# A change to a kernel

A Trainium2 kernel in raw Bass. Each change is traced through the code before it is run; then its result is given, and at the end why.

## The inputs

From the reference program:

~~~python
D_MODEL = 1024
BATCH = 1
SEQ = 1024
DEPTH = 1
N_META = 16
RWKV_HEADS = 8
HEAD_SIZE = 64
RWKV_WIDTH = RWKV_HEADS * HEAD_SIZE
CONV_GROUPS = 8
CONV_WIDTH = D_MODEL // 2
CONV_K = 3
DECAY_LORA = 64
AAA_LORA = 64
GATE_LORA = 128
N_EXPERTS = 32
TOP_K = 4
D_FF = D_MODEL
SWIGLU_ALPHA = 1.702
SWIGLU_LIMIT = 7.0
MOE_BLOCK = 128
NORM_EPS = 1e-5
LNX_EPS = 64e-5
IN_COLS = 3 * RWKV_WIDTH + 3 * CONV_WIDTH + 2 * D_MODEL
kernel_name = "hybrid_rwkv7_shortconv_moe_block"
_drawn_inputs = setup_inputs
def setup_inputs(seed: int = 0) -> dict:
    key = jax.random.key(seed)
    ks = iter(jax.random.split(key, 48))
    f32 = jnp.float32
    R, C, D = RWKV_WIDTH, CONV_WIDTH, D_MODEL
    def nrm(shape, scale):
        return scale * jax.random.normal(next(ks), shape, f32)
    def uni(shape):
        return jax.random.uniform(next(ks), shape, f32, 0.2, 0.8)
    n = jnp.arange(R, dtype=f32) / (R - 1)
    w0_base = (-6.5 + 5.0 * n ** 0.85)[None, :]
    return {
        "x": nrm((BATCH, SEQ, D), 1.0),
        "meta_tokens": nrm((N_META, D), 1.0),
        "ln1_g": 1.0 + nrm((DEPTH, D), 0.01),
        "w_in": nrm((DEPTH, D, IN_COLS), D ** -0.5),
        "mu_r": uni((DEPTH, R)),
        "mu_k": uni((DEPTH, R)),
        "mu_v": uni((DEPTH, R)),
        "mu_w": uni((DEPTH, D)),
        "mu_a": uni((DEPTH, D)),
        "mu_g": uni((DEPTH, D)),
        "w0": w0_base + nrm((DEPTH, R), 0.1),
        "w_w1": nrm((DEPTH, D, DECAY_LORA), D ** -0.5),
        "w_w2": nrm((DEPTH, DECAY_LORA, R), 0.1 * DECAY_LORA ** -0.5),
        "a0": nrm((DEPTH, R), 0.1),
        "w_a1": nrm((DEPTH, D, AAA_LORA), D ** -0.5),
        "w_a2": nrm((DEPTH, AAA_LORA, R), AAA_LORA ** -0.5),
        "w_g1": nrm((DEPTH, D, GATE_LORA), D ** -0.5),
        "w_g2": nrm((DEPTH, GATE_LORA, R), GATE_LORA ** -0.5),
        "k_k": 0.85 + nrm((DEPTH, R), 0.05),
        "k_a": 1.0 + nrm((DEPTH, R), 0.05),
        "r_k": nrm((DEPTH, R), 0.1),
        "lnx_g": 1.0 + nrm((DEPTH, R), 0.01),
        "lnx_b": nrm((DEPTH, R), 0.01),
        "w_o_rwkv": nrm((DEPTH, R, D), R ** -0.5),
        "conv_w": nrm((DEPTH, CONV_K, C), CONV_K ** -0.5),
        "w_o_conv": nrm((DEPTH, C, D), C ** -0.5),
        "w_o": nrm((DEPTH, D, D), D ** -0.5),
        "ln2_g": 1.0 + nrm((DEPTH, D), 0.01),
        "w_router": nrm((DEPTH, D, N_EXPERTS), D ** -0.5),
        "b_router": nrm((DEPTH, N_EXPERTS), 0.01),
        "w_e_gate": nrm((DEPTH, N_EXPERTS, D, D_FF), D ** -0.5),
        "b_e_gate": nrm((DEPTH, N_EXPERTS, D_FF), 0.01),
        "w_e_up": nrm((DEPTH, N_EXPERTS, D, D_FF), D ** -0.5),
        "b_e_up": nrm((DEPTH, N_EXPERTS, D_FF), 0.01),
        "w_e_down": nrm((DEPTH, N_EXPERTS, D_FF, D), D_FF ** -0.5),
        "b_e_down": nrm((DEPTH, N_EXPERTS, D), 0.01),
        "lnf_g": 1.0 + nrm((D,), 0.01),
    }
def setup_inputs(seed=0):
    import zlib
    import numpy as np
    out = dict(_drawn_inputs(seed))
    spreads = {}
    factors = {'mu_w': 8.0,
     'w_w1': 6.143,
     'w_w2': 4.264,
     'lnx_g': 13.944,
     'lnx_b': 13.353,
     'b_e_gate': 23.103,
     'b_e_up': 29.151,
     'b_e_down': 53.166,
     'lnf_g': 154.469,
     'ln2_g': 3.18,
     'b_router': 2.936}
    for name, (base, spread) in spreads.items():
        noise = np.random.default_rng([zlib.crc32(name.encode()), seed]).standard_normal(out[name].shape)
        drawn = base * np.exp(spread * noise) if base else spread * noise
        out[name] = jnp.asarray(drawn.astype(out[name].dtype))
    for name, factor in factors.items():
        out[name] = (out[name] * factor).astype(out[name].dtype)
    return out
~~~

## The kernel

This version passes the check below. Parts that the changes do not touch are left out, as marked.

~~~python
from contextlib import ExitStack
import concourse.bass as bass
from concourse import mybir
class Plan:
    def __init__(self, nc, at):
        self.nc, self.at = nc, at
    def __call__(self, name, shape, dt=mybir.dt.float32):
        size = 4
        for n in shape[1:]:
            size *= n
        t = self.nc.alloc_sbuf_tensor_at(name, shape, dt, offset=self.at)
        self.at += (size + 31) // 32 * 32
        return t[(slice(None),) * len(shape)]
def mixing_program(nc, ctx, a, bank, keep, shared):
    f32 = mybir.dt.float32
    f32r = mybir.dt.float32r
    u32 = mybir.dt.uint32
    ALU = mybir.AluOpType
    ACT = mybir.ActivationFunctionType
    AX = mybir.AxisListType
    D = 1024
    META = 16
    TOK = 1040
    NT = 10
    TP = TOK // NT
    KT = D // 128
    RW = 512
    NJ = RW // 128
    HS = 64
    NCH = 4
    CH = TOK // NCH
    NU = 2 * NT
    NB = NU // 4
    LEVELS = 7
    EPS = 1e-5
    LNX_EPS = 64e-5
    DECAY = 0.6065306597126334
    def sem(name):
        return ctx.enter_context(nc.semaphore(name))
    ident, eps_t, h_all, zero_out, wo_add = shared['ident'], shared['eps_t'], shared['h_all'], shared['zero_out'], shared['wo_add']
# ... lines 41 to 43 left out
    START = shared['start']
    wk = Plan(nc, START)
    AT = wk("AT", [TP, NU, 4, TP])
# ... lines 47 to 53 left out
    X = wk("X", [TP, NU, 128])
# ... lines 55 to 57 left out
    S = wk("S", [128, NT + 1, HS])
    U = Plan(nc, START + 4 * NU * 4 * TP)("U", [TP, NU, HS])
# ... lines 60 to 134 left out
    WO_EARLY = 6
# ... lines 136 to 145 left out
    def wo_raw(q):
        return wo_early[:, q, :] if q < WO_EARLY else wo_late[:, q - WO_EARLY, :]
    def wo_lo(q):
        return wo_early_lo[:, q, :] if q < WO_EARLY else wo_late_lo[:, q - WO_EARLY, :]
    shared.update(mT=mT, wo_hi=wo_hi, wo_raw=wo_raw, wo_lo=wo_lo, m_hi=m_hi, m_lo=m_lo, WO_EARLY=WO_EARLY,
                  after_hi=wk.at + 4 * KT * D, after_wo=wo.at, rt_end=early_at)
    VEC = {}
# ... lines 153 to 158 left out
    JV = {name: i for i, name in enumerate(('mu_r', 'mu_k', 'mu_v', 'w0', 'a0', 'k_k', 'k_a', 'r_k', 'lnx_g', 'lnx_b'))}
    def pj(name):
        return vj[:, JV[name]:JV[name] + 1]
    TA = 'bkav'
    Y_BANK = (0, 1, 7)
    PE_J = ([('z', c) for c in range(NCH)] + [('p', 'r', 0), ('p', 'r', 1)] + [('n', c) for c in range(NCH)]
# ... lines 165 to 167 left out
    STEPS = [(l, b) for l in range(1, LEVELS) for b in range(NB)]
# ... lines 169 to 180 left out
    ACT_J = ([('p', 'k', c) for c in range(NCH)] + [(x, c) for c in range(NCH) for x in 'za'] + ['sq', 'E1', 'E2', 'E0', ('p', 'r', 0), ('p', 'r', 1)]
# ... lines 182 to 186 left out
    DVE_J = (['k_d', 'k', 'kkr'] + [('cs', c) for c in range(NT)]
# ... lines 188 to 199 left out
    POOL_J = ['vj', 'w2', 'wg2', 'rows', 'cols'] + [(x, b) for b in range(NB) for x in ('M0', 'R0')]
    class Order:
        def __init__(self, sem, labels):
            self.sem, self.labels, self.next = sem, {x: i for i, x in enumerate(labels)}, 0
            assert len(self.labels) == len(labels)
        def done(self, eng, label, j, passed=None):
            eng.wait_ge(self.sem, j * len(self.labels) + self.labels[label] + 1)
            if passed is not None:
                eng.sem_inc(passed, 1)
        def mark(self, ins, label):
            assert self.labels[label] == self.next, label
            self.next = (self.next + 1) % len(self.labels)
            ins.then_inc(self.sem, 1)
# ... lines 213 to 257 left out
    def cols(w, c0, n=128):
        return w[:, bass.ds(c0, n)].rearrange("(k p) c -> p k c", p=128)
    def x_tile(t):
        if t == 0:
            return [((0, META), a['meta_tokens']), ((META, TP), a['x'][0:TP - META, :])]
        return [((0, TP), a['x'][TP * t - META:TP * (t + 1) - META, :])]
# ... lines 264 to 271 left out
        def load(i, c0):
            sp.dma_start(ring[:, i, :, :], cols(w_in, c0)).then_inc(ring_in[i], 16)
# ... lines 274 to 299 left out
        def load_gate(d, into, arrived, i):
            if i < 2:
                sp.dma_start(into[:, i, :, :], cols(w_in, d * 128 + 6 * RW + D * i)).then_inc(arrived[i], 16)
            else:
                sp.dma_start(into[:, 2, 0:4, :], cols(a['w_o_rwkv'], d * 128)).then_inc(arrived[2], 16)
                sp.dma_start(into[:, 2, 4:8, :], cols(a['w_o_conv'], d * 128)).then_inc(arrived[2], 16)
        def load_gates(d, into, arrived):
            for i in range(3):
                load_gate(d, into, arrived, i)
# ... lines 309 to 328 left out
        def step(ins):
            n[0] += 1
            ins.then_inc(pool_c, 1)
            pool.wait_ge(pool_c, n[0])
        def select(out, op, base, pattern, cm, fill):
            step(nc.gpsimd.affine_select(out=out, in_=out, compare_op=op, fill=fill, base=base, pattern=pattern,
                                         channel_multiplier=cm))
# ... lines 336 to 389 left out
    def evac_groups():
        return ((0, 4), (4, 8), (8, 10))
# ... lines 392 to 414 left out
            def project_out(x, c, bk):
                act_j.mark(nc.scalar.activation(pb[:, 'rkv'.index(x), 2 + CH * c:2 + CH * (c + 1)], bank[bk][:, 0:CH], ACT.Copy),
                           ('p', x, c))
# ... lines 418 to 481 left out
        def tokens_hi(c):
            nc.scalar.activation(xm_hi[:, :, CH * c:CH * (c + 1)], xnT[:, :, CH * c:CH * (c + 1)], ACT.Copy
                                 ).then_inc(xm_hi_done, 1)
        def weights_hi(i, arrived):
            act.wait_ge(ring_in[i], arrived)
            nc.scalar.activation(ring_hi[:, i, :, :], ring[:, i, :, :], ACT.Copy).then_inc(ring_hi_done, 1)
        def weights2_hi(i, arrived):
            act.wait_ge(ring2_in[i], arrived)
            nc.scalar.activation(ring2_hi[i][:, :, :], ring2[:, i, :, :], ACT.Copy).then_inc(ring2_hi_done, 1)
# ... lines 491 to 523 left out
    def on_vector(dve):
        def xnT_copy(t):
            dve.wait_ge(xnT_ps, t + 1)
            for h in range(2):
                nc.vector.tensor_tensor(xnT[:, 4 * h:4 * h + 4, TP * t:TP * (t + 1)],
                                        bank[2 * (t % 2) + h][:, 0:4 * TP].rearrange("p (k t) -> p k t", k=4),
                                        vec[:, VEC['ln1_g'] + 4 * h:VEC['ln1_g'] + 4 * h + 4].unsqueeze(2).to_broadcast(
                                            [128, 4, TP]), ALU.mult).then_inc(xnT_done, 1)
        nc.vector.memset(eps_t[:, :], EPS).then_inc(dve_c, 1)
        nc.vector.memset(zero, 0.0).then_inc(dve_c, 1)
        nc.vector.memset(epsx_t[:, :], LNX_EPS).then_inc(dve_c, 1)
# ... lines 535 to 563 left out
        def tt(label, out, a_, b_, op):
            dve_j.mark(nc.vector.tensor_tensor(out, a_, b_, op), label)
        def stt(label, out, in0, s, in1, op0, op1):
            dve_j.mark(nc.vector.scalar_tensor_tensor(out=out, in0=in0, scalar=s, in1=in1, op0=op0, op1=op1), label)
        def chunks(x):
            return x.rearrange("p (c t) -> p c t", t=TP)
# ... lines 570 to 572 left out
            def shift_mix(x, dst):
                i = 'rkv'.index(x)
                act_j.done(dve, ('p', x, NCH - 1), j)
                tt(x + '_d', dst[:, :], pb[:, i, 1:TOK + 1], pb[:, i, 2:TOK + 2], ALU.subtract)
                dve_j.done(dve, x + '_d', j)
                stt(x, dst[:, :], dst[:, :], pj('mu_' + x), pb[:, i, 2:TOK + 2], ALU.mult, ALU.add)
# ... lines 579 to 617 left out
            def transpose_blocks(l, b):
                if l == 0:
                    pool_j.done(dve, ('R0', b), j)
                else:
                    dve_j.done(dve, ('R', l, b), j)
                dve_j.mark(nc.vector.transpose(Tw[:, 4 * b:4 * b + 4, :].rearrange("p u n -> p (u n)"),
                                               Rw[:, 4 * b:4 * b + 4, :].rearrange("p u n -> p (u n)")), ('T', l, b))
# ... lines 625 to 695 left out
        def tokens_lo(c):
            dve.wait_ge(xm_hi_done, c + 1)
            t = slice(CH * c, CH * (c + 1))
            nc.vector.tensor_tensor(xm_lo[:, :, t], xnT[:, :, t], xm_hi[:, :, t].bitcast(f32), ALU.subtract
                                    ).then_inc(xm_lo_done, 1)
        def weights_lo(i, n):
            dve.wait_ge(ring_hi_done, n)
            nc.vector.tensor_tensor(ring_lo[:, i, :, :], ring[:, i, :, :], ring_hi[:, i, :, :].bitcast(f32), ALU.subtract
                                    ).then_inc(ring_lo_done, 1)
        def weights2_lo(i, n):
            dve.wait_ge(ring2_hi_done, n)
            nc.vector.tensor_tensor(ring2_lo[:, i, :, :], ring2[:, i, :, :], ring2_hi[i][:, :, :].bitcast(f32), ALU.subtract
                                    ).then_inc(ring2_lo_done, 1)
# ... lines 709 to 767 left out
        def mm(ps, lhsT, rhs, start=True, stop=True):
            return nc.tensor.matmul(ps, lhsT, rhs, start=start, stop=stop)
        def hp(h):
            return slice(HS * h, HS * (h + 1))
        def tp(c):
            return slice(TP * c, TP * (c + 1))
        def project_keys():
            for c in range(NCH):
                for k in range(KT):
                    ins = mm(bank[2 + c][:, 0:CH], ring[:, 1, k, :], xnT[:, k, CH * c:CH * (c + 1)], k == 0, k == KT - 1)
                ins.then_inc(k_ps, 1)
# ... lines 779 to 847 left out
            def transpose_r(l, b):
                if b >= 2:
                    act_j.done(pe, ('T', l, b - 2), j)
                for m in range(4):
                    ins = nc.tensor.transpose(bank[6 + b % 2][0:TP, TP * m:TP * (m + 1)], Rm[:, 4 * b + m, :], ident[0:TP, 0:TP])
                pe_j.mark(ins, ('X', l, b))
# ... lines 854 to 914 left out
            def y_at(c, h):
                g = min(c // 4, 2)
                return bank[Y_BANK[g]][hp(h), TP * (c - 4 * g):TP * (c - 4 * g + 1)]
# ... lines 918 to 960 left out
        def three(ps, w_hi, w_lo, t, start, stop):
            mm(ps, w_hi, xm_hi[:, t[0], t[1]], start, False)
            mm(ps, w_hi, xm_lo[:, t[0], t[1]], False, False)
            return mm(ps, w_lo, xm_hi[:, t[0], t[1]], False, stop)
# ... lines 965 to 1006 left out
def experts_program(nc, ctx, a, bank, shared, out):
# ... lines 1008 to 1010 left out
    ALU = mybir.AluOpType
    ACT = mybir.ActivationFunctionType
    AX = mybir.AxisListType
    D = 1024
    META = 16
    TOK = 1040
    NT = 10
    TP = TOK // NT
    KT = D // 128
    E = 32
    TOPK = 4
    LIMIT = 7.0
    ALPHA = 1.702
    EPS = 1e-5
    ROWS = 128
    OV = 32
    WIDE = ROWS + OV
    MAXR = shared['rounds']
    SLOTS = shared['slots']
    MAXQ = 96
    assert MAXR < MAXQ
    HK, HC = 4, 512
    NPIECE = 12
    NRING = 4
    NRAW = 6
    LEAD = 3
    ident, eps_t, h_all, zero_out, wo_add = shared['ident'], shared['eps_t'], shared['h_all'], shared['zero_out'], shared['wo_add']
# ... lines 1038 to 1040 left out
    def sem(name):
        return ctx.enter_context(nc.semaphore(name))
    gate_ps, up_ps, y_ps, ov_ps, tx_ps, ta_ps = bank[0], bank[1], bank[2:4], bank[4:6], bank[6], bank[7]
    mT, wo_hi, wo_raw, wo_lo, m_hi, m_lo = (shared[x] for x in ('mT', 'wo_hi', 'wo_raw', 'wo_lo', 'm_hi', 'm_lo'))
    WO_EARLY = shared['WO_EARLY']
    raw_at = shared['after_h']
    sb = Plan(nc, raw_at + (4 * KT * TOK + 31) // 32 * 32)
    table = sb("table", [1, MAXQ + 1], u32)
# ... lines 1049 to 1051 left out
    FT = (TOK - META) // 128
    h_fin = Plan(nc, shared['start'])("h_fin", [128, FT, D])
    fss = sb("fss", [128, FT])
    frs = sb("frs", [128, FT])
    dump = sb("dump_e", [128, 16])
    LAST_COUNTS = (TOK - 1) // ROWS
# ... lines 1058 to 1081 left out
    before = rt("before", [TP, NT + 1, E])
# ... lines 1083 to 1116 left out
    def raw_piece(j):
        s = j % NRAW
        return raw_first[:, s, :, :] if s < 4 else raw_rest[:, s - 4, :, :]
# ... lines 1120 to 1136 left out
    xo_rows = ex("xo_rows", [ROWS, D])
    bias_t = ex("bias_t", [128, D], f32r)
# ... lines 1139 to 1153 left out
    WO_SPLITS = {}
# ... lines 1155 to 1187 left out
    def sems(name, n):
        return [sem(f"{name}{i}") for i in range(n)]
# ... lines 1190 to 1210 left out
    pads_done = sem("pads_done")
# ... lines 1212 to 1224 left out
    X_WIDE = (7, 8, 9, 10)
    def x_bank(f, wide):
        return ov_ps[0] if f == 1 and not wide else tx_ps
    def piece_of(j):
        if j < 8:
            return (w_gate, w_up)[j // 2 % 2], j % 2, j // 4
        return w_down, (j - 8) // 2, j % 2
    def on_sync(sp):
# ... lines 1233 to 1246 left out
        n_wide = sp.value_load(starts[0:1, MAXQ:MAXQ + 1], min_val=1, max_val=E)
        rounds = sp.value_load(table[0:1, MAXQ:MAXQ + 1], min_val=2, max_val=MAXR - 1)
# ... lines 1249 to 1251 left out
        def load(e_reg, n, j, wide):
            if wide:
                sp.wait_ge(ov_used, n + 1 - NRAW)
            else:
                sp.wait_ge(lo_done, n + 1 - NRAW + NRING)
            sp.sem_inc(sp_passed, 1)
            load_now(e_reg, j)
        def load_now(e_reg, j):
            w, kh, ch = piece_of(j)
            sp.dma_start(raw_piece(j).rearrange("p k c -> p (k c)"),
                         w[bass.ds(e_reg, 1), kh, ch, :, :].rearrange("a p c -> (a p) c")).then_inc(raw_in[j % NRAW], 16)
        e0 = sp.value_load(table[0:1, 0:1], min_val=0, max_val=E - 1)
        sp.wait_ge(lo_done, NRING)
        for j in range(NRAW):
            if j == 2:
                sp.wait_ge(rows_in[0], 16)
            load_now(e0, j)
        for first, last, wide in ((0, n_wide, True), (n_wide, rounds, False)):
            with sp.Fori(first, last) as r:
                e = sp.value_load(table[0:1, bass.ds(r, 1)], min_val=0, max_val=E - 1)
                e_next = sp.value_load(table[0:1, bass.ds(r + 1, 1)], min_val=0, max_val=E - 1)
                for j in range(NRAW, NPIECE + NRAW):
                    load(e if j < NPIECE else e_next, r * NPIECE + j, j % NPIECE, wide)
        sp.dma_start(gf_b, lnf_g.partition_broadcast(128)).then_inc(gf_in, 16)
        sp.wait_ge(y_out[0], rounds * 16 + 16)
        sp.sem_inc(sp_passed, 1)
        sp.wait_ge(y_out[1], n_wide * 32 + 32)
        sp.sem_inc(sp_passed, 1)
        h_parts = h_d[META:TOK, :].rearrange("(p t) c -> p t c", t=FT)
# ... lines 1281 to 1287 left out
        for s in range(NRAW):
            sp.wait_ge(raw_in[s], rounds * (16 * NPIECE // NRAW) + 16)
            sp.sem_inc(sp_passed, 1)
    def on_gpsimd(pool):
# ... lines 1292 to 1319 left out
        rows = slot_d.rearrange("(n q s) a -> n q (s a)", q=99, s=ROWS)
        for n in range((E + 1) * SLOTS // ROWS // 99):
            pool.dma_start(rows[n], no_slot.rearrange("q s a -> q (s a)")).then_inc(no_slot_out, 16)
        pool.wait_ge(no_slot_out, 16 * ((E + 1) * SLOTS // ROWS // 99))
        for t in range(NT):
            pool.wait_ge(dest_done, t + 1)
            pool.wait_ge(gate_done, t + 1)
            for k in range(TOPK):
                a = t * TOPK + k
                nc.gpsimd.indirect_dma_start(out=slot_d, out_offset=bass.IndirectOffsetOnAxis(ap=dest[:, a:a + 1], axis=0),
                                             in_=tok_gate[:, a, :], in_offset=None).then_inc(scattered, 16)
        pool.wait_ge(table_done, 1)
        n_wide = pool.value_load(starts[0:1, MAXQ:MAXQ + 1], min_val=1, max_val=E)
        rounds = pool.value_load(table[0:1, MAXQ:MAXQ + 1], min_val=2, max_val=MAXR - 1)
        pool.wait_ge(scattered, 16 * NT * TOPK)
        pool.wait_ge(hn_out[0], 16 * (NT // 2))
        pool.wait_ge(hn_out[1], 16 * (NT // 2))
        def make_pads():
            nc.gpsimd.memset(xo_rows, 0.0).then_inc(pads_done, 1)
            nc.gpsimd.memset(bias_t.bitcast(f32), 0.0).then_inc(pads_done, 1)
            nc.gpsimd.iota(part_ov, pattern=[[4, 2]], base=0, channel_multiplier=0).then_inc(pads_done, 1)
            pool.wait_ge(pads_done, 3)
            for c in range(1, 4):
                nc.gpsimd.iota(part_ov[OV * c:OV * (c + 1), :], pattern=[[4, 2]], base=c, channel_multiplier=0).then_inc(pads_done, 1)
            pool.wait_ge(pads_done, 6)
            pool.dma_start(h_d[TOK:TOK + 64, :], xo_rows[OV:OV + 64, :]).then_inc(y_out[0], 16)
            for n in range(2):
                pool.dma_start(h_d[TOK + 64 + OV * n:TOK + 64 + OV * (n + 1), :], xo_rows[96:128, :]).then_inc(y_out[1], 16)
        def gather(r, wide):
            start = pool.value_load(starts[0:1, bass.ds(r, 1)], min_val=0, max_val=E * SLOTS)
            pool.dma_start(next_t, slot_d[bass.ds(start, ROWS), :]).then_inc(idx_in[0], 16)
            if wide:
                for c in range(4):
                    pool.dma_start(next_ov[OV * c:OV * (c + 1), :], slot_d[bass.ds(start + ROWS, OV), :]).then_inc(idx_in[1], 16)
            if isinstance(r, int) and r == 0:
                make_pads()
            pool.wait_ge(idx_in[0], r * 16 + 16)
            pool.sem_inc(pool_passed, 1)
            nc.gpsimd.indirect_dma_start(out=x_rows, out_offset=None, in_=hn_d,
                                         in_offset=bass.IndirectOffsetOnAxis(ap=next_t[:, 0:1], axis=0)).then_inc(rows_in[0], 16)
            if wide:
                pool.wait_ge(idx_in[1], r * 64 + 64)
                pool.sem_inc(pool_passed, 1)
                nc.gpsimd.indirect_dma_start(out=xo_rows[0:OV, :], out_offset=None, in_=hn_d,
                                             in_offset=bass.IndirectOffsetOnAxis(ap=next_ov[0:OV, 0:1], axis=0)
                                             ).then_inc(rows_in[1], 16)
        def get_biases(r):
            e = pool.value_load(table[0:1, bass.ds(r, 1)], min_val=0, max_val=E - 1)
            pool.dma_start(bias_t[0:6, :], bias_d[bass.ds(e, 1), :, :].rearrange("a n c -> (a n) c")).then_inc(bias_got, 16)
        h_parts = h_d.rearrange("t (m x) -> (t m) x", x=128)
        pool.wait_ge(bias_out, 96)
        gather(0, True)
        get_biases(0)
        pool.wait_ge(rows_in[0], 16)
        pool.wait_ge(rows_in[1], 16)
        nc.gpsimd.tensor_copy(mid_t, next_t).then_inc(mid_kept, 1)
        nc.gpsimd.tensor_copy(mid_ov, next_ov).then_inc(mid_kept, 1)
        pool.wait_ge(mid_kept, 2)
        pool.wait_ge(xT_ps[3], 1)
        gather(1, True)
        pool.wait_ge(h_out, 16 * NT)
        for first, last, wide in ((0, n_wide, True), (n_wide, rounds, False)):
            with pool.Fori(first, last) as r:
                pool.wait_ge(y_out[0], r * 16 + 16)
                pool.wait_ge(y_out[1], r * 32 + 32 if wide else n_wide * 32 + 32)
                pool.sem_inc(pool_passed, 1)
                nc.gpsimd.tensor_copy(slot_t, mid_t).then_inc(slot_kept, 1)
# ... lines 1387 to 1394 left out
                else:
                    pool.wait_ge(slot_kept, r + n_wide + 1)
                pool.wait_ge(rows_in[0], r * 16 + 32)
                pool.wait_ge(rows_in[1], r * 16 + 32 if wide else n_wide * 16 + 32)
                pool.sem_inc(pool_passed, 1)
                nc.gpsimd.tensor_copy(mid_t, next_t).then_inc(mid_kept, 1)
# ... lines 1401 to 1403 left out
                else:
                    pool.wait_ge(mid_kept, r + n_wide + 3)
                pool.sem_inc(pool_passed, 1)
                if wide:
# ... lines 1408 to 1422 left out
                if wide:
                    pool.wait_ge(y_read[1], r * 2 + 4)
                    pool.sem_inc(pool_passed, 1)
                    for n in range(2):
                        nc.gpsimd.indirect_dma_start(out=h_parts, out_offset=bass.IndirectOffsetOnAxis(ap=row_ov[:, n:n + 1], axis=0),
                                                     in_=yo_rows[:, n, :], in_offset=None, compute_op=ALU.add).then_inc(y_out[1], 16)
        pool.wait_ge(bias_got, rounds * 16 + 16)
        pool.wait_ge(rows_in[0], rounds * 16 + 32)
        pool.sem_inc(pool_passed, 1)
    def on_scalar(act):
        def gate_exp(u):
            act.wait_ge(gexp_in, u + 1)
            nc.scalar.activation(gates[:, u, :], gates[:, u, :], ACT.Exp).then_inc(gexp_done, 1)
        def split_m_hi(t):
            if t >= 2:
                act.wait_ge(wo_ps, 2 * (t - 1))
            nc.scalar.activation(m_hi[:, t % 2, :, :], mT[:, :, TP * t:TP * (t + 1)], ACT.Copy).then_inc(wo_m_hi_done, 1)
        def split_wo_hi(q):
            if q == 0:
                act.wait_ge(wo_in[0], 16)
            if q == WO_EARLY:
                act.wait_ge(wo_in[1], 16)
            if q == KT:
                act.wait_ge(wo_in[2], 16)
            nc.scalar.activation(wo_hi[:, q // KT, q % KT, :], wo_raw(q), ACT.Copy).then_inc(wo_m_hi_done, 1)
# ... lines 1448 to 1454 left out
        for t in range(NT + 1):
# ... lines 1456 to 1458 left out
                act.wait_ge(pool_const, 9)
                nc.scalar.activation(kind_row, kind_f, ACT.Copy).then_inc(kind_done, 1)
                nc.scalar.activation(kind_ov, kind_f[:, :, 0:OV], ACT.Copy).then_inc(kind_done, 1)
            if t >= 1:
                u = t - 1
                act.wait_ge(hnT_ps, u + 1)
                if u >= 2:
                    act.wait_ge(logit_ps, u - 1)
                for h in range(2):
                    nc.scalar.activation(hnT[:, u % 2, 4 * h:4 * h + 4, :],
                                         bank[4 + h][:, 0:4 * TP].rearrange("p (k t) -> p k t", k=4),
                                         ACT.Copy).then_inc(hnT_done, 1)
            if t < NT:
                act.wait_ge(wo_add, 2 * (t + 1))
                if t >= 1:
                    act.wait_ge(sq_done, t)
                nc.scalar.activation(junk, h_all[:, t, :], ACT.Square, accum_out=ss[:, t:t + 1]).then_inc(sq_done, 1)
                act.wait_ge(sq_done, t + 1)
                nc.scalar.activation(rstd[:, t:t + 1], ss[:, t:t + 1], ACT.Sqrt, bias=eps_t[0:TP, :], scale=1.0 / D
                                     ).then_inc(std_done, 1)
            if t + 2 < NT:
                split_m_hi(t + 2)
            if t >= 2:
                gate_exp(t - 2)
        gate_exp(NT - 1)
        act.wait_ge(table_done, 1)
        n_wide = act.value_load(starts[0:1, MAXQ:MAXQ + 1], min_val=1, max_val=E)
        rounds = act.value_load(table[0:1, MAXQ:MAXQ + 1], min_val=2, max_val=MAXR - 1)
        def split_hi(n, use, j):
            act.wait_ge(raw_in[j % NRAW], use)
            act.wait_ge(piece_used, n + 1)
            nc.scalar.activation(w_hi[:, j % NRING, :, :], raw_piece(j), ACT.Copy).then_inc(hi_done, 1)
        def x_hi_part(r, f, wide):
            act.wait_ge(xT_ps[f], r + 1)
            tx = x_bank(f, wide)[:, :].rearrange("p (k s) -> p k s", k=4)
            if f < 2:
                nc.scalar.activation(x_hi[:, 4 * f:4 * f + 4, :], tx, ACT.Copy).then_inc(xhi_done[f], 1)
            else:
                nc.scalar.activation(x_ov[:, 4 * (f - 2):4 * (f - 2) + 4, :], tx[:, :, 0:OV], ACT.Copy).then_inc(xov_done[f - 2], 1)
        def a_hi_part(r, h):
            act.wait_ge(aT_ps[0], r * 2 + h + 2)
            nc.scalar.activation(a_hi[:, 4 * h:4 * h + 4, :], ta_ps[:, :].rearrange("p (k s) -> p k s", k=4),
                                 ACT.Copy).then_inc(ahi_done, 1)
        def a_ov_part(r, h):
            act.wait_ge(aT_ps[1], r * 2 + h + 2)
            nc.scalar.activation(a_ov[:, 4 * h:4 * h + 4, :], ta_ps[:, 0:128].rearrange("p (c s) -> p c s", c=4),
                                 ACT.Copy).then_inc(aov_done, 1)
# ... lines 1506 to 1509 left out
        for j in range(2, NRING):
            split_hi(j, 16, j)
        for first, last, wide in ((0, n_wide, True), (n_wide, rounds, False)):
            with act.Fori(first, last) as r:
                for j in range(NPIECE):
# ... lines 1515 to 1520 left out
                    if j in (10, 11):
                        n = j - 10
                        if j == 10:
# ... lines 1524 to 1527 left out
                            else:
                                act.wait_ge(slot_kept, r + n_wide + 1)
                        act.wait_ge(piece_used, r * NPIECE + j + 1 + NRING)
                        nc.scalar.activation(y_rows[:, HC * n:HC * (n + 1)], y_ps[n][:, :], ACT.Copy,
                                             scale=slot_t[:, 1:2].bitcast(f32)).then_inc(y_read[0], 1)
                        if wide and j == 11:
                            act.wait_ge(ov_used, r * NPIECE + NPIECE)
                            for n in range(2):
                                nc.scalar.activation(yo_rows[:, n, :], ov_ps[n][:, 0:128], ACT.Copy,
                                                     scale=slot_ov[:, 1:2].bitcast(f32)).then_inc(y_read[1], 1)
                    if j in (1, 5):
# ... lines 1539 to 1542 left out
                        if wide:
                            act.wait_ge(gu_read[1], r * 4 + 2 * h + 3)
                            act.wait_ge(glu_done[1], r * 2 + h + 1)
                            nc.scalar.activation(s_ov, g_ov, ACT.Sigmoid, scale=ALPHA).then_inc(sig_done[1], 1)
                    if j == 4 and wide:
                        a_hi_part(r, 0)
                    if j == 5:
# ... lines 1550 to 1561 left out
        for t in range(FT):
# ... lines 1563 to 1567 left out
            act.wait_ge(fsq_done, t + 1)
            nc.scalar.activation(frs[:, t:t + 1], fss[:, t:t + 1], ACT.Sqrt, bias=eps_t[:, :], scale=1.0 / D
                                 ).then_inc(fstd_done, 1)
    def on_vector(dve):
        steps = [0]
        def link(ins):
            steps[0] += 1
            ins.then_inc(route, 1)
            dve.wait_ge(route, steps[0])
# ... lines 1577 to 1579 left out
        for i, (s, n) in enumerate(free):
            nc.vector.memset(dump[:, i:i + 1], 0.0).then_inc(s, n)
        def choose(u):
            dve.wait_ge(logit_ps, u + 1)
            nc.vector.tensor_tensor(lg[:, u % 2, :], bank[6 + u % 2][0:TP, 0:E], br_b, ALU.add).then_inc(lg_read, 1)
            dve.wait_ge(lg_read, u + 1)
            link(nc.vector.max(top_v[:, u, :], lg[:, u % 2, :]))
            link(nc.vector.max_index(top_i[:, u, :], top_v[:, u, :], lg[:, u % 2, :]))
            nc.vector.tensor_tensor(gates[:, u, :], top_v[:, u, 0:TOPK], top_v[:, u, 0:1].to_broadcast([TP, TOPK]),
                                    ALU.subtract).then_inc(gexp_in, 1)
            link(nc.vector.tensor_copy(top_f[:, u, :], top_i[:, u, 0:TOPK]))
            dve.wait_ge(pool_const, 6)
            link(nc.vector.tensor_tensor(onehot[:, u % 2, :, :], iota_e.unsqueeze(1).to_broadcast([TP, TOPK, E]),
                                         top_f[:, u, :].unsqueeze(2).to_broadcast([TP, TOPK, E]), ALU.is_equal))
            link(nc.vector.tensor_reduce(chosen[:, u, :], onehot[:, u % 2, :, :].rearrange("p k e -> p e k"), axis=AX.X, op=ALU.add))
            nc.vector.tensor_tensor(before[:, u + 1, :], before[:, u, :], chosen[:, u, :], ALU.add).then_inc(chosen_done, 1)
            dve.wait_ge(chosen_done, u + 1)
        def place(u):
            dve.wait_ge(rank_ps, u + 1)
            nc.vector.tensor_tensor(rank[:, u % 2, :], bank[6 + u % 2][0:TP, E:2 * E], first_slot, ALU.add).then_inc(rank_read, 1)
            dve.wait_ge(rank_read, u + 1)
            link(nc.vector.tensor_tensor(slot_at[:, u % 2, :, :], onehot[:, u % 2, :, :],
                                         rank[:, u % 2, :].unsqueeze(1).to_broadcast([TP, TOPK, E]), ALU.mult))
            link(nc.vector.tensor_reduce(dest_f[:, u, :], slot_at[:, u % 2, :, :], axis=AX.X, op=ALU.add))
            nc.vector.tensor_copy(dest[:, TOPK * u:TOPK * (u + 1)], dest_f[:, u, :]).then_inc(dest_done, 1)
            dve.wait_ge(gexp_done, u + 1)
            link(nc.vector.tensor_reduce(gsum[:, u:u + 1], gates[:, u, :], axis=AX.X, op=ALU.add))
            link(nc.vector.reciprocal(gsum[:, u:u + 1], gsum[:, u:u + 1]))
            dve.wait_ge(pool_const, 12)
            nc.vector.tensor_scalar(tok_gate[:, TOPK * u:TOPK * (u + 1), 1].bitcast(f32), gates[:, u, :], gsum[:, u:u + 1], None,
                                    ALU.mult).then_inc(gate_done, 1)
        def split_m_lo(t):
            dve.wait_ge(wo_m_hi_done, WO_SPLITS['m', t])
            nc.vector.tensor_tensor(m_lo[:, t % 2, :, :], mT[:, :, TP * t:TP * (t + 1)], m_hi[:, t % 2, :, :].bitcast(f32),
                                    ALU.subtract).then_inc(wo_m_lo_done, 1)
        def split_wo_lo(q):
            dve.wait_ge(wo_m_hi_done, WO_SPLITS['w', q])
            nc.vector.tensor_tensor(wo_lo(q), wo_raw(q), wo_hi[:, q // KT, q % KT, :].bitcast(f32), ALU.subtract
                                    ).then_inc(wo_m_lo_done, 1)
        split_m_lo(0)
        for q in range(KT):
            split_wo_lo(q)
        split_m_lo(1)
        for q in range(KT, 2 * KT):
            split_wo_lo(q)
        link(nc.vector.memset(before[:, 0, :], 0.0))
        for t in range(NT):
            if t % 2 == 0:
                dve.wait_ge(h_in[t // 2], 48 if t == 0 else 32)
            for n in range(2):
                dve.wait_ge(wo_ps, 2 * t + n + 1)
                nc.vector.tensor_tensor(h_all[:, t, 512 * n:512 * (n + 1)], bank[2 * (t % 2) + n][0:TP, :],
                                        h_all[:, t, 512 * n:512 * (n + 1)], ALU.add).then_inc(wo_add, 1)
            dve.wait_ge(std_done, t + 1)
            nc.vector.reciprocal(rstd[:, t:t + 1], rstd[:, t:t + 1]).then_inc(rstd_done, 1)
            dve.wait_ge(rstd_done, t + 1)
            if t == 0:
                dve.wait_ge(const_in, 48)
            if t >= 2:
                dve.wait_ge(hn_out[t % 2], 16 * (t // 2))
                dve.wait_ge(hnT_ps, t - 1)
            nc.vector.scalar_tensor_tensor(out=hn[:, t % 2, :], in0=h_all[:, t, :], scalar=rstd[:, t:t + 1], in1=g2_b,
                                           op0=ALU.mult, op1=ALU.mult).then_inc(hn_done, 1)
            if t + 2 < NT:
                split_m_lo(t + 2)
            if t >= 1:
                choose(t - 1)
            if t >= 2:
                place(t - 2)
            if t == 4:
                dve.wait_ge(bias_hi_done, 1)
                nc.vector.tensor_tensor(bias_lo, bias_rows, bias_hi.bitcast(f32), ALU.subtract).then_inc(bias_lo_done, 1)
        place(NT - 2)
        choose(NT - 1)
        place(NT - 1)
        dve.wait_ge(rank_ps, NT + 1)
        link(nc.vector.tensor_copy(cnt, bank[0][0:TP, 0:E]))
        link(nc.vector.tensor_tensor(passed, cnt.unsqueeze(2).to_broadcast([TP, E, LAST_COUNTS + 1]), marks, ALU.is_gt))
        link(nc.vector.tensor_reduce(full, passed, axis=AX.X, op=ALU.add))
        link(nc.vector.tensor_scalar(over, cnt, float(ROWS), None, ALU.is_gt))
        link(nc.vector.scalar_tensor_tensor(out=wides, in0=cnt, scalar=float(WIDE) + 0.5, in1=over, op0=ALU.is_lt, op1=ALU.mult))
# ... lines 1661 to 1683 left out
        nc.vector.tensor_scalar(q_out[:, 0:1], q_e, float(E - 1), None, ALU.min).then_inc(q_done, 1)
        link(nc.vector.tensor_copy(table[0:1, MAXQ:MAXQ + 1], total_f[0:1, :]))
        link(nc.vector.tensor_copy(starts[0:1, MAXQ:MAXQ + 1], n_wide_f[0:1, :]))
        dve.wait_ge(q_ps, 1)
        link(nc.vector.tensor_copy(table[0:1, 0:MAXQ], bank[2][0:1, 0:MAXQ]))
        nc.vector.tensor_copy(starts[0:1, 0:MAXQ], bank[3][0:1, 0:MAXQ]).then_inc(table_done, 1)
        dve.wait_ge(table_done, 1)
        n_wide = dve.value_load(starts[0:1, MAXQ:MAXQ + 1], min_val=1, max_val=E)
        rounds = dve.value_load(table[0:1, MAXQ:MAXQ + 1], min_val=2, max_val=MAXR - 1)
        def split_lo(n, j):
            dve.wait_ge(hi_done, n + 1)
            nc.vector.tensor_tensor(w_lo[:, j % NRING, :, :], raw_piece(j),
                                    w_hi[:, j % NRING, :, :].bitcast(f32), ALU.subtract).then_inc(lo_done, 1)
        def x_lo_part(r, f, wide):
            dve.wait_ge(xhi_done[f], r + 1)
            part = (slice(None), slice(4 * f, 4 * f + 4), slice(None))
            nc.vector.tensor_tensor(x_lo[part], x_bank(f, wide)[:, :].rearrange("p (k s) -> p k s", k=4), x_hi[part].bitcast(f32),
                                    ALU.subtract).then_inc(xlo_done[f], 1)
        def a_lo_part(r, h):
            dve.wait_ge(ahi_done, r * 2 + h + 1)
            part = (slice(None), slice(4 * h, 4 * h + 4), slice(None))
            nc.vector.tensor_tensor(a_lo[part], ta_ps[:, :].rearrange("p (k s) -> p k s", k=4), a_hi[part].bitcast(f32),
                                    ALU.subtract).then_inc(alo_done, 1)
# ... lines 1707 to 1710 left out
        for j in range(2, LEAD):
            split_lo(j, j)
        for first, last, wide in ((0, n_wide, True), (n_wide, rounds, False)):
            main = (gate_ps[:, :], up_ps[:, :], g_t, s_t, u_t)
            over_ = (ov_ps[0][:, 0:128], ov_ps[1][:, 0:128], g_ov, s_ov, u_ov)
            tiles = (main, over_) if wide else (main,)
            with dve.Fori(first, last) as r:
                for j in range(NPIECE):
# ... lines 1719 to 1725 left out
                    if j in (3, 7):
# ... lines 1727 to 1736 left out
                        for t, (gp, up, g, s, u) in enumerate(tiles):
                            dve.wait_ge(glu_mid[t], r * 2 + h + 1)
                            dve.wait_ge(sig_done[t], r * 2 + h + 1)
                            nc.vector.tensor_tensor(u, u, s, ALU.mult).then_inc(glu_done[t], 1)
                    if j == 6 and not wide:
                        a_lo_part(r, 0)
                    if j == 7 and wide:
                        x_lo_part(r + 1, 0, wide)
                    if j == 8:
# ... lines 1746 to 1748 left out
                    split_lo(r * NPIECE + j + LEAD, (j + LEAD) % NPIECE)
                    if j == 4 and wide:
                        a_lo_part(r, 0)
                    if j == 8 and not wide:
                        x_lo_part(r + 1, 0, wide)
        dve.wait_ge(gf_in, 16)
        def finish(t):
            dve.wait_ge(fstd_done, t + 1)
            nc.vector.reciprocal(frs[:, t:t + 1], frs[:, t:t + 1]).then_inc(frs_done, 1)
            dve.wait_ge(frs_done, t + 1)
            nc.vector.scalar_tensor_tensor(out=h_fin[:, t, :], in0=h_fin[:, t, :], scalar=frs[:, t:t + 1], in1=gf_b,
                                           op0=ALU.mult, op1=ALU.mult).then_inc(fin_done, 1)
        for t in range(FT):
            finish(t)
    def on_tensor(pe):
        def project_out(t, n):
            if n == 0:
                pe.wait_ge(wo_m_lo_done, WO_SPLITS['m', t])
            if t >= 2:
                pe.wait_ge(wo_add, 2 * (t - 2) + n + 1)
            ps = bank[2 * (t % 2) + n][0:TP, :]
            for k in range(KT):
                if t == 0:
                    pe.wait_ge(wo_m_lo_done, WO_SPLITS['w', KT * n + k])
                nc.tensor.matmul(ps, m_hi[:, t % 2, k, :], wo_hi[:, n, k, :], start=k == 0, stop=False)
                nc.tensor.matmul(ps, m_hi[:, t % 2, k, :], wo_lo(KT * n + k), start=False, stop=False)
                ins = nc.tensor.matmul(ps, m_lo[:, t % 2, k, :], wo_hi[:, n, k, :], start=False, stop=k == KT - 1)
            ins.then_inc(wo_ps, 1)
        pe.wait_ge(gate_mul, 3 * KT * 4 + 6)
        def rank_tile(u):
            pe.wait_ge(chosen_done, u + 1)
            if u == 0:
                pe.wait_ge(pool_const, 2)
                pe.wait_ge(dve_const, 1)
            if u >= 2:
                pe.wait_ge(rank_read, u - 1)
            ps = bank[6 + u % 2][0:TP, E:2 * E]
            nc.tensor.matmul(ps, tri, chosen[:, u, :], start=True, stop=False)
            nc.tensor.matmul(ps, ones[:, 0:TP], before[:, u, :], start=False, stop=True).then_inc(rank_ps, 1)
        for t in range(NT + 1):
            u = t - 1
            if t < NT:
                project_out(t, 0)
            if t >= 2:
                rank_tile(t - 2)
            if t >= 1:
                pe.wait_ge(hn_done, u + 1)
                if u >= 1:
                    pe.wait_ge(hnT_done, 2 * u)
                for k in range(KT):
                    ins = nc.tensor.transpose(bank[4 + k // 4][:, (k % 4) * TP:(k % 4 + 1) * TP],
                                              hn[:, u % 2, k * 128:(k + 1) * 128], ident[0:TP, 0:TP])
                ins.then_inc(hnT_ps, 1)
            if t < NT:
                project_out(t, 1)
            if t >= 1:
                if u == 0:
                    pe.wait_ge(const_in, 48)
                pe.wait_ge(hnT_done, 2 * (u + 1))
                if u >= 2:
                    pe.wait_ge(rank_read, u - 1)
                for k in range(KT):
                    ins = nc.tensor.matmul(bank[6 + u % 2][0:TP, 0:E], hnT[:, u % 2, k, :], wr_t[:, k, :],
                                           start=k == 0, stop=k == KT - 1)
                ins.then_inc(logit_ps, 1)
        rank_tile(NT - 1)
        pe.wait_ge(wo_add, 2 * NT)
        nc.tensor.matmul(bank[0][0:TP, 0:E], ones[:, 0:TP], before[:, NT, :], start=True, stop=True).then_inc(rank_ps, 1)
# ... lines 1817 to 1819 left out
        pe.wait_ge(table_done, 1)
        n_wide = pe.value_load(starts[0:1, MAXQ:MAXQ + 1], min_val=1, max_val=E)
        rounds = pe.value_load(table[0:1, MAXQ:MAXQ + 1], min_val=2, max_val=MAXR - 1)
        pe.wait_ge(kind_done, 1)
        def x_part(r, f, wide):
            pe.wait_ge(rows_in[f // 2], r * 16 + 16)
            if wide and f in (1, 2):
                pe.wait_ge(xlo_done[f - 1], r + 1)
            if f == 3:
                pe.wait_ge(xov_done[0], r + 1)
            for k in range(4):
                c = (4 * (f % 2) + k) * 128
                ins = nc.tensor.transpose(x_bank(f, wide)[:, k * 128:(k + 1) * 128], (x_rows, xo_rows)[f // 2][:, c:c + 128], ident[:, :])
            ins.then_inc(xT_ps[f], 1)
        def a_part(r, h, wide):
            pe.wait_ge(glu_done[0], r * 2 + h + 2)
            pe.wait_ge(alo_done, r * 2 + h + 1)
            if wide:
                pe.wait_ge(aov_done, r * 2 + h + 1)
            for k in range(4):
                ins = nc.tensor.transpose(ta_ps[:, k * 128:(k + 1) * 128], u_t[:, k * 128:(k + 1) * 128], ident[:, :])
            ins.then_inc(aT_ps[0], 1)
        def a_ov_part(r, h):
            pe.wait_ge(glu_done[1], r * 2 + h + 2)
            pe.wait_ge(alo_done, r * 2 + h + 2)
            nc.tensor.transpose(ta_ps[:, 0:128], u_ov, ident[:, :]).then_inc(aT_ps[1], 1)
        def products(ps, m_hi, m_lo, slot, k0, start, stop):
            for k in range(HK):
                hi, lo = m_hi[:, k0 + k, :], m_lo[:, k0 + k, :]
                nc.tensor.matmul(ps[:, :], hi, w_hi[:, slot, k, :], start=start and k == 0, stop=False)
                nc.tensor.matmul(ps[:, :], hi, w_lo[:, slot, k, :], start=False, stop=False)
                ins = nc.tensor.matmul(ps[:, :], lo, w_hi[:, slot, k, :], start=False, stop=stop and k == HK - 1)
            return ins
        def ov_products(ps, m, j, k0, start, stop):
            for k in range(HK):
                for c in range(4):
                    ins = nc.tensor.matmul(ps[OV * c:OV * (c + 1), 0:128], m[:, k0 + k, :], raw_piece(j)[:, k, 128 * c:128 * (c + 1)],
                                           start=start and k == 0, stop=stop and k == HK - 1)
            return ins
        def ov_bias(ps, kind, c0, start, stop):
            for c in range(4):
                ins = nc.tensor.matmul(ps[OV * c:OV * (c + 1), 0:128], kind_ov[:, kind, :],
                                       bias_t[:, c0 + 128 * c:c0 + 128 * (c + 1)].bitcast(f32), start=start, stop=stop)
            return ins
        for f in range(4):
            x_part(0, f, True)
        for first, last, wide in ((0, n_wide, True), (n_wide, rounds, False)):
            with pe.Fori(first, last) as r:
                for j in range(8):
# ... lines 1869 to 1928 left out
            if wide:
                pe.wait_ge(aov_done, n_wide * 2 + 1)
                pe.wait_ge(y_read[1], n_wide * 2 + 2)
                for f in range(2):
                    pe.wait_ge(xov_done[f], n_wide + 1)
                pe.sem_inc(pe_passed, 1)
    return on_sync, on_gpsimd, on_scalar, on_vector, on_tensor
def program(nc, a, out):
    f32 = mybir.dt.float32
    u32 = mybir.dt.uint32
    TOK, D, E, TOPK, ROWS = 1040, 1024, 32, 4, 128
    TP, NT = 104, 10
    MAXR = (TOK * TOPK + E * (ROWS - 1)) // ROWS + 2
    with ExitStack() as ctx:
        bank = [ctx.enter_context(nc.psum_tensor(f"bank{i}", [128, 512], f32)) for i in range(8)]
        hn_d = nc.dram_tensor("hn_d", (TOK + ROWS, D), f32).ap()
        h_d = nc.dram_tensor("h_d", (TOK + ROWS, D), f32).ap()
        slots = (TOK + ROWS - 1) // ROWS * ROWS
        slot_d = nc.dram_tensor("slot_d", ((E + 1) * slots, 2), u32).ap()
        bias_d = nc.dram_tensor("bias_d", (E, 6, D), f32).ap()
# ... lines 1949 to 1954 left out
        shared['zero_out'] = ctx.enter_context(nc.semaphore("zero_out"))
        for name in ("wo_add", "gate_mul"):
            shared[name] = ctx.enter_context(nc.semaphore(name))
        shared["h_in"] = [ctx.enter_context(nc.semaphore(f"h_in{n}")) for n in range(NT // 2)]
        shared["wo_in"] = [ctx.enter_context(nc.semaphore(f"wo_in{n}")) for n in range(3)]
# ... lines 1960 to 1967 left out
        def _(sp):
            for part in (mixing, experts):
                part[0](sp)
        @block.gpsimd
        def _(pool):
            for part in (mixing, experts):
                part[1](pool)
        @block.scalar
        def _(act):
            for part in (mixing, experts):
                part[2](act)
        @block.vector
        def _(dve):
            for part in (mixing, experts):
                part[3](dve)
        @block.tensor
        def _(pe):
            for part in (mixing, experts):
                part[4](pe)
_INS = ['x', 'meta_tokens', 'ln1_g', 'w_in', 'mu_r', 'mu_k', 'mu_v', 'mu_w', 'mu_a', 'mu_g', 'w0', 'w_w1', 'w_w2', 'a0', 'w_a1', 'w_a2',
        'w_g1', 'w_g2', 'k_k', 'k_a', 'r_k', 'lnx_g', 'lnx_b', 'w_o_rwkv', 'conv_w', 'w_o_conv', 'w_o', 'ln2_g', 'w_router', 'b_router',
        'w_e_gate', 'b_e_gate', 'w_e_up', 'b_e_up', 'w_e_down', 'b_e_down', 'lnf_g']
_VECTORS = ['mu_w', 'mu_a', 'mu_g', 'ln1_g', 'mu_r', 'mu_k', 'mu_v', 'w0', 'a0', 'k_k', 'k_a', 'r_k', 'lnx_g', 'lnx_b', 'conv_w']
def kernel(**inputs):
# ... lines 1992 to 1999 left out
    for name, x in laid_out.items():
# ... lines 2001 to 2004 left out
        ap = nc.dram_tensor(f"in_{name}", x.shape, _mybir.dt.from_np(x.dtype), kind="ExternalInput").ap()
        a[name] = ap if name in ('meta_tokens', 'lnf_g') else ap[0]
    out = nc.dram_tensor("out_0", (1024, 1024), _mybir.dt.float32, kind="ExternalOutput").ap()
# ... lines 2008 to 2011 left out
~~~

## The check

Each version is built for the chip and then run in the instruction-level simulator with its race detector on. The run must end, and the outputs must be finite and agree with the reference within bounds. A version can fail by a data race, a semaphore race, a deadlock, NaN or inf, wrong values, a read of memory that it has not written, or a refusal by the build. The simulator fills memory that was never written with NaN and refuses most reads of bytes that still belong to an earlier tile.

## Change 1, to the kernel above

~~~diff
--- before.py
+++ after.py
@@ -1329,14 +1329,10 @@
                 nc.gpsimd.indirect_dma_start(out=slot_d, out_offset=bass.IndirectOffsetOnAxis(ap=dest[:, a:a + 1], axis=0),
                                              in_=tok_gate[:, a, :], in_offset=None).then_inc(scattered, 16)
         pool.wait_ge(table_done, 1)
-        n_wide = pool.value_load(starts[0:1, MAXQ:MAXQ + 1], min_val=1, max_val=E)
-        rounds = pool.value_load(table[0:1, MAXQ:MAXQ + 1], min_val=2, max_val=MAXR - 1)
         pool.wait_ge(scattered, 16 * NT * TOPK)
         pool.wait_ge(hn_out[0], 16 * (NT // 2))
         pool.wait_ge(hn_out[1], 16 * (NT // 2))
         def make_pads():
-            nc.gpsimd.memset(xo_rows, 0.0).then_inc(pads_done, 1)
-            nc.gpsimd.memset(bias_t.bitcast(f32), 0.0).then_inc(pads_done, 1)
             nc.gpsimd.iota(part_ov, pattern=[[4, 2]], base=0, channel_multiplier=0).then_inc(pads_done, 1)
             pool.wait_ge(pads_done, 3)
             for c in range(1, 4):
@@ -1351,12 +1347,13 @@
             if wide:
                 for c in range(4):
                     pool.dma_start(next_ov[OV * c:OV * (c + 1), :], slot_d[bass.ds(start + ROWS, OV), :]).then_inc(idx_in[1], 16)
-            if isinstance(r, int) and r == 0:
-                make_pads()
             pool.wait_ge(idx_in[0], r * 16 + 16)
             pool.sem_inc(pool_passed, 1)
             nc.gpsimd.indirect_dma_start(out=x_rows, out_offset=None, in_=hn_d,
                                          in_offset=bass.IndirectOffsetOnAxis(ap=next_t[:, 0:1], axis=0)).then_inc(rows_in[0], 16)
+            if isinstance(r, int) and r == 0:
+                nc.gpsimd.memset(xo_rows, 0.0).then_inc(pads_done, 1)
+                pool.wait_ge(pads_done, 1)
             if wide:
                 pool.wait_ge(idx_in[1], r * 64 + 64)
                 pool.sem_inc(pool_passed, 1)
@@ -1369,7 +1366,12 @@
         h_parts = h_d.rearrange("t (m x) -> (t m) x", x=128)
         pool.wait_ge(bias_out, 96)
         gather(0, True)
+        nc.gpsimd.memset(bias_t.bitcast(f32), 0.0).then_inc(pads_done, 1)
+        pool.wait_ge(pads_done, 2)
         get_biases(0)
+        n_wide = pool.value_load(starts[0:1, MAXQ:MAXQ + 1], min_val=1, max_val=E)
+        rounds = pool.value_load(table[0:1, MAXQ:MAXQ + 1], min_val=2, max_val=MAXR - 1)
+        make_pads()
         pool.wait_ge(rows_in[0], 16)
         pool.wait_ge(rows_in[1], 16)
         nc.gpsimd.tensor_copy(mid_t, next_t).then_inc(mid_kept, 1)
@@ -1468,6 +1470,9 @@
                     nc.scalar.activation(hnT[:, u % 2, 4 * h:4 * h + 4, :],
                                          bank[4 + h][:, 0:4 * TP].rearrange("p (k t) -> p k t", k=4),
                                          ACT.Copy).then_inc(hnT_done, 1)
+            if 2 <= t < NT:
+                gate_exp(t - 2)
+                nc.scalar.activation(frs[:, 0:1], eps_t[:, :], ACT.Sqrt)
             if t < NT:
                 act.wait_ge(wo_add, 2 * (t + 1))
                 if t >= 1:
@@ -1478,8 +1483,8 @@
                                      ).then_inc(std_done, 1)
             if t + 2 < NT:
                 split_m_hi(t + 2)
-            if t >= 2:
-                gate_exp(t - 2)
+            if t == NT - 1:
+                gate_exp(NT - 2)
         gate_exp(NT - 1)
         act.wait_ge(table_done, 1)
         n_wide = act.value_load(starts[0:1, MAXQ:MAXQ + 1], min_val=1, max_val=E)
@@ -1630,6 +1635,10 @@
                 dve.wait_ge(wo_ps, 2 * t + n + 1)
                 nc.vector.tensor_tensor(h_all[:, t, 512 * n:512 * (n + 1)], bank[2 * (t % 2) + n][0:TP, :],
                                         h_all[:, t, 512 * n:512 * (n + 1)], ALU.add).then_inc(wo_add, 1)
+                if n == 0 and t >= 2:
+                    place(t - 2)
+            if t == NT - 1:
+                choose(t - 1)
             dve.wait_ge(std_done, t + 1)
             nc.vector.reciprocal(rstd[:, t:t + 1], rstd[:, t:t + 1]).then_inc(rstd_done, 1)
             dve.wait_ge(rstd_done, t + 1)
@@ -1642,10 +1651,8 @@
                                            op0=ALU.mult, op1=ALU.mult).then_inc(hn_done, 1)
             if t + 2 < NT:
                 split_m_lo(t + 2)
-            if t >= 1:
+            if 1 <= t < NT - 1:
                 choose(t - 1)
-            if t >= 2:
-                place(t - 2)
             if t == 4:
                 dve.wait_ge(bias_hi_done, 1)
                 nc.vector.tensor_tensor(bias_lo, bias_rows, bias_hi.bitcast(f32), ALU.subtract).then_inc(bias_lo_done, 1)
@@ -1789,7 +1796,7 @@
             u = t - 1
             if t < NT:
                 project_out(t, 0)
-            if t >= 2:
+            if 2 <= t < NT:
                 rank_tile(t - 2)
             if t >= 1:
                 pe.wait_ge(hn_done, u + 1)
@@ -1799,6 +1806,8 @@
                     ins = nc.tensor.transpose(bank[4 + k // 4][:, (k % 4) * TP:(k % 4 + 1) * TP],
                                               hn[:, u % 2, k * 128:(k + 1) * 128], ident[0:TP, 0:TP])
                 ins.then_inc(hnT_ps, 1)
+            if t == NT:
+                rank_tile(NT - 2)
             if t < NT:
                 project_out(t, 1)
             if t >= 1:
~~~

### Trace

1. The hunks, in order.
 a. Pool: the `n_wide` and `rounds` loads move after `get_biases(0)`, and the memsets of `xo_rows` and `bias_t` leave `make_pads` (`pads_done`).
 b. `gather(0)`: the `xo_rows` memset and `wait_ge(pads_done, 1)` now follow the `x_rows` gather.
 c. Pool after `gather(0)`: `bias_t` memset, wait 2, `get_biases(0)`, the loads, `make_pads()`.
 d. ACT: for t 2..9, `gate_exp(t-2)` comes before the `wo_add` wait, plus an unsignalled Sqrt `eps_t` -> `frs[:, 0:1]`.
 e. ACT: `gate_exp(8)` at the end of t=9.
 f. DVE: `place(t-2)` sits between the two h adds, and `choose(8)` before the `std_done` wait of t=9.
 g. DVE: the old `choose` and `place` sites shrink.
 h. PE: at t=10, `rank_tile(8)` moves behind the transposes of u=9.

2. Count of `pads_done`. The `xo_rows` memset gives 1 (wait 1), the `bias_t` memset gives 2 (wait 2), the first iota gives 3 (wait 3), and three iotas give 6 (wait 6). Each increment is waited before the next group, so every printed threshold has one meaning.

3. Can the gather into `xo_rows[0:OV]` overtake the memset? `pool.wait_ge(pads_done, 1)` stands before that gather is issued. PE reads all 128 rows after `rows_in[1]` reaches 16, which follows the gather and so the memset. The pad DMAs read rows 32..127 while the gather writes rows 0..31, which are disjoint. `x_rows` is a different tensor from the one the memset writes.

4. Bias rows. `bias_t` is zeroed, wait 2 holds, then `get_biases(0)` writes rows 0..5 with `bias_got`. The memset still stands after the `scattered`, `hn_out` and `bias_out` waits, so any earlier owner ordered by those remains ordered.

5. Moved register loads. `table_done` is still waited first. `gather(0, True)` and `make_pads` use neither `n_wide` nor `rounds`; the first printed use is the Fori. `gather(0)` loads `starts` itself. The pad DMAs still supply `y_out[0]`=16 and `y_out[1]`=32 before the round loop waits r*16+16 and r*32+32. No engine feeds Pool something that depends on the pads before those DMAs.

6. DVE at t=2: add n=0, then `place(0)`, which waits `rank_ps` 1 and `gexp_done` 1. PE at t=2 runs `project_out(2,0)`, then `rank_tile(0)`, needing `chosen_done` 1 from `choose(0)` at DVE t=1. ACT at t=2 copies hnT for u=1 (`hnT_ps` 2), then `gate_exp(0)` needing `gexp_in` 1, also from `choose(0)`. Does `gate_exp` wait for an add that waits for it? It now stands before `act.wait_ge(wo_add, 6)`, so the add n=1 behind `place(0)` is not needed. `hnT_ps` 2 needs `hn_done` 2 from DVE t=1. No cycle.

7. Middle trip, t=5. `place(3)` needs `rank_ps` 4 from `rank_tile(3)`, which waits `chosen_done` 4 (`choose(3)`, DVE t=4) and `rank_read` 2 (`place(1)`, DVE t=3). `gate_exp(3)` needs `gexp_in` 4, from DVE t=4. PE's `project_out(5,1)` waits `wo_add` 8, met at t=3. Good.

8. Last DVE trip, t=9: add, `place(7)`, add, `choose(8)`. `choose(8)` waits `logit_ps` 9. PE t=9 must finish `project_out(9,1)` (`wo_add` 16, met at t=7) and see `hnT_done` 18 and `rank_read` 7. ACT t=9 starts with the u=8 copies, giving 18, before anything that waits on DVE t=9. `place(6)` ran at t=8, giving `rank_read` 7. ACT's Square needs `wo_add` 20, met after `place(7)`, whose exp ACT has already issued. ACT's `gate_exp(8)` then needs `choose(8)`, which does not need `std_done` 10. This closes.

9. PE t=10: the transposes wait `hn_done` 10 and `hnT_done` 18, then `rank_tile(8)` waits `chosen_done` 9 and `rank_read` 7. The logits of u=9 wait `hnT_done` 20 and `rank_read` 8 (`place(7)`). `rank_tile(9)` waits `chosen_done` 10 and `rank_read` 8. DVE runs `place(8)` at `rank_ps` 9, `choose(9)` at `logit_ps` 10, `place(9)` at `rank_ps` 10. Increment order matches unit order.

10. PSUM banks 6 and 7. `rank_tile(8)` writes bank 6, whose logits were read before `chosen_done` 9. Logits 9 go to bank 7, whose rank(7) was read under `rank_read` 8. In the middle trip `rank_tile(3)` and logits 4 use banks 7 and 6; logits 5 re-enter bank 7 only after `rank_read` 4, which is `place(3)`. The Trainium skill's page on PSUM says the first matmul clears the has_written bits of the whole bank and quadrants, not the data, so finished logits are unharmed and no accumulation group is open there.

11. Double buffers. `onehot[:, u % 2]` of unit 6 is consumed by `place(6)` at t=8 before `choose(8)` rewrites it. `place(7)` reads slot 1 at t=9, and `choose(9)` rewrites it after the loop. `lg` and `rank` alternate likewise. `gates[:, u]` is per unit.

12. The dummy Sqrt. `eps_t` is written in mixing and the old code already reads it on all 128 partitions at the end. `frs` is [128, 8] in `sb`, next to `dump`, which DVE memsets at the start of the experts part, so the neighbouring bytes are already free then. SBUF fp32 in and out is legal on ScalarE. The value is finite and overwritten by the final `frs` write.

13. Do repeated unsignalled writes to `frs[:, 0:1]` race? Between those of t=2 and t=3, ACT issues the Square with `sq_done` and executes `act.wait_ge(sq_done, t + 1)`. The skill's TensorE page calls the ScalarE queue strict FIFO, so the Square behind the dummy finishes after it, and the wait covers it. The same chain precedes the final write, with `fsq_done` besides. A detector that credits only each instruction's own increment would object; the text supports FIFO coverage.

14. Left-out lines: other readers of `pads_done` or `part_ov`, if any, and `WO_SPLITS` cannot be checked. The moved calls add no `wo_m_hi_done` or `wo_m_lo_done` increment, so split order stays.

15. Forecast: no certain fault emerges. The riskiest access is the unsignalled `frs[:, 0:1]` write, closed by the self-wait on `sq_done` after a later FIFO instruction. The remaining risk is a race report there; the version is expected to pass.

Verdict before the run: it passes the check (chance of passing: 80 in 100).

### Result

The version passed the check. It also gave the right result on a Trainium2 chip.

## Why change 1 passed

A near version deadlocked:

~~~text
DeadlockException: Deadlock detected!
simulate(): machine quiescent with 15 timeline(s) still parked — deadlock:
  Core 0: DVE waits for ACT, ACT waits for DVE.
  The program has branches, so an instruction said to be still to come may never run.
  Core 0: DVE is stuck at I-3858 (TensorReduce, kernel.py:1610): gexp_done (Sem186) is 0 and must be >= 1. ACT I-2117 (Activation, kernel.py:1437) would add 1, but comes 5 instructions after I-2110, where ACT is stuck; 9 more instructions would add to it.
[cut]
~~~

From that version to this one:

~~~diff
--- before.py
+++ after.py
@@ -1471,5 +1471,6 @@
                                          bank[4 + h][:, 0:4 * TP].rearrange("p (k t) -> p k t", k=4),
                                          ACT.Copy).then_inc(hnT_done, 1)
-            if t == NT - 1:
+            if 2 <= t < NT:
+                gate_exp(t - 2)
                 nc.scalar.activation(frs[:, 0:1], eps_t[:, :], ACT.Sqrt)
             if t < NT:
@@ -1483,6 +1484,6 @@
             if t + 2 < NT:
                 split_m_hi(t + 2)
-            if t >= 2:
-                gate_exp(t - 2)
+            if t == NT - 1:
+                gate_exp(NT - 2)
         gate_exp(NT - 1)
         act.wait_ge(table_done, 1)
~~~

The tightest place is DVE trip t=2. `place(t - 2)` now stands between the two h additions and waits `dve.wait_ge(gexp_done, u + 1)`, so `gexp_done` must be 1 while `wo_add` is only 5. ACT trip 2 waits `act.wait_ge(wo_add, 2 * (t + 1))`, that is 6, and the sixth increment is the n=1 addition behind `place(0)`.

The line that holds it is `gate_exp(t - 2)` under `if 2 <= t < NT:`, issued before that wait. It needs only `gexp_in` 1, from `choose(0)` in DVE trip 1.

The near version kept `gate_exp(t - 2)` after the Square, the Sqrt and `split_m_hi`. Its message has DVE at a TensorReduce, with `gexp_done` 0 where 1 is needed. Of `place`, that is the `gsum` reduction. ACT is stuck at I-2110, ahead of I-2117, which would add 1. The printed part does not name the semaphore of I-2110, but it says that ACT waits for DVE. Between the hnT copies and `gate_exp(0)` in ACT trip 2, the only printed wait on a semaphore that DVE raises, apart from `gexp_in`, which `choose(0)` has already raised, is `wo_add` 6. The rule comes from the code, since each engine takes its waits in program order, and the message confirms the cycle.

The last trip also closes: `choose(8)` precedes the `std_done` wait, and `gate_exp(8)` at the end of ACT trip 9 feeds only `place(8)` after the DVE loop.

The trace in hindsight. The forecast was right. Step 6 decided it: it asked whether `gate_exp` waits for an add that waits for it, and closed that with the `wo_add` 6 wait standing later. This is the near version's cycle. Recounted and correct: `pads_done` 1, 2, 3, 6; `wo_add` 8, 16 and 20; `hnT_done` 18 and 20; `rank_read` 7 and 8. Step 12 rests partly on a guess: that `frs` bytes are free because `dump` beside them is memset; the `free` list is left out. Step 14 names `WO_SPLITS` and other `pads_done` readers as unseen. The pass settles step 13's doubt for the simulator: its detector accepted the repeated unsignalled writes of `frs[:, 0:1]`. The separate chip run gave the right result.

To carry over. When work that waits on another engine is moved between two increments, check that the other engine issues the awaited instruction before its own wait for the later increment, on the first, a middle and the last trip.
